# A change to a kernel

A Trainium2 kernel in raw Bass. Each change is traced through the code before it is run; then its result is given, and at the end why.

## The inputs

From the reference program:

~~~python
D_MODEL = 1024
BATCH = 1
SEQ = 1024
DEPTH = 2
SC_GROUPS = 8
SC_GROUP_DIM = 64
SC_WIDTH = SC_GROUPS * SC_GROUP_DIM
CONV_WIDTH = 3
ATT_HEADS = 8
HEAD_DIM = 64
IDX_HEADS = 4
IDX_DIM = 64
TOPK_MAX = 256
Q_BLOCK = 128
ROT_DIM = HEAD_DIM // 4
ROPE_THETA = 500000.0
IDX_SCALE = (IDX_HEADS * IDX_DIM) ** -0.5
ATT_SCALE = HEAD_DIM ** -0.5
SG_GROUPS = 8
SG_GROUP_DIM = 64
SG_WIDTH = SG_GROUPS * SG_GROUP_DIM
SG_CHUNK = 128
GLA_HEADS = 4
GLA_DK = 64
GLA_DV = 128
GLA_RANK = 16
GLA_CHUNK = 64
GATE_NORMALIZER = 16.0
D_FF = 2816
EPS = 1e-6
LN_EPS = 1e-5
N_EVEN = (DEPTH + 1) // 2
N_ODD = DEPTH // 2
EVEN_SIZES = (3 * SC_WIDTH, ATT_HEADS * HEAD_DIM, HEAD_DIM, HEAD_DIM, IDX_HEADS * IDX_DIM, IDX_DIM, IDX_HEADS)
EVEN_COLS = int(sum(EVEN_SIZES))
EVEN_SPLIT = tuple(int(c) for c in np.cumsum(EVEN_SIZES)[:-1])
EVEN_MIX = SC_WIDTH + ATT_HEADS * HEAD_DIM
ODD_COLS = int(sum(ODD_SIZES))
ODD_SPLIT = tuple(int(c) for c in np.cumsum(ODD_SIZES)[:-1])
def setup_inputs(seed: int = 0) -> dict:
    key = jax.random.key(seed)
    ks = iter(jax.random.split(key, 32))
    def nrm(shape, scale):
        return jax.random.normal(next(ks), shape, jnp.float32) * scale
    def gain(shape):
        return 1.0 + nrm(shape, 0.1)
    x = nrm((BATCH, SEQ, D_MODEL), 1.0)
    offsets = jax.random.randint(next(ks), (BATCH, 1), 0, 1024, dtype=jnp.int32)
    positions = jnp.arange(SEQ, dtype=jnp.int32)[None, :] + offsets
    return {
        'x': x,
        'positions': positions,
        'ev_norm': gain((N_EVEN, D_MODEL)),
        'ev_w_in': nrm((N_EVEN, D_MODEL, EVEN_COLS), D_MODEL ** -0.5),
        'sc_conv_w': nrm((N_EVEN, CONV_WIDTH, SC_WIDTH), CONV_WIDTH ** -0.5),
        'q_norm': gain((N_EVEN, HEAD_DIM)),
        'k_norm': gain((N_EVEN, HEAD_DIM)),
        'ev_w_out': nrm((N_EVEN, EVEN_MIX, D_MODEL), EVEN_MIX ** -0.5),
        'od_norm': gain((N_ODD, D_MODEL)),
        'od_w_in': nrm((N_ODD, D_MODEL, ODD_COLS), D_MODEL ** -0.5),
        'sg_ln_g': gain((N_ODD, SG_WIDTH)),
        'sg_ln_b': nrm((N_ODD, SG_WIDTH), 0.1),
        'sg_w': nrm((N_ODD, SG_GROUPS, SG_CHUNK, SG_CHUNK), SG_CHUNK ** -0.5),
        'sg_b': gain((N_ODD, SG_GROUPS, SG_CHUNK)),
        'gla_w_gate': nrm((N_ODD, GLA_RANK, GLA_HEADS * GLA_DK), GLA_RANK ** -0.5),
        'gla_b_gate': nrm((N_ODD, GLA_HEADS * GLA_DK), 0.1),
        'gla_o_norm': gain((N_ODD, GLA_DV)),
        'od_w_out': nrm((N_ODD, ODD_MIX, D_MODEL), ODD_MIX ** -0.5),
        'ffn_norm': gain((DEPTH, D_MODEL)),
        'ffn_w_up': nrm((DEPTH, D_MODEL, 2 * D_FF), D_MODEL ** -0.5),
        'ffn_conv_w': nrm((DEPTH, CONV_WIDTH, 2 * D_FF), CONV_WIDTH ** -0.5),
        'ffn_conv_b': nrm((DEPTH, 2 * D_FF), 0.01),
        'ffn_w_down': nrm((DEPTH, D_FF, D_MODEL), D_FF ** -0.5),
    }
def setup_inputs(seed=0):
    import zlib
    import numpy as np
    out = dict(_drawn_inputs(seed))
    spreads = {}
    factors = {'q_norm': 5.163, 'k_norm': 4.957, 'gla_b_gate': 4.522, 'ffn_conv_b': 6.054}
    for name, (base, spread) in spreads.items():
        noise = np.random.default_rng([zlib.crc32(name.encode()), seed]).standard_normal(out[name].shape)
        drawn = base * np.exp(spread * noise) if base else spread * noise
        out[name] = __import__('jax').numpy.asarray(drawn.astype(out[name].dtype))
    for name, factor in factors.items():
        out[name] = (out[name] * factor).astype(out[name].dtype)
    return out
~~~

## The kernel

This version passes the check below. Parts that the changes do not touch are left out, as marked.

~~~python
from contextlib import ExitStack
import concourse.bass as bass
from concourse import mybir
F32 = mybir.dt.float32
F16 = mybir.dt.float16
I32 = mybir.dt.int32
U8 = mybir.dt.uint8
ALU = mybir.AluOpType
ACT = mybir.ActivationFunctionType
AX_X = mybir.AxisListType.X
P = 128
D = 1024
T = 1024
KT = D // P
NB = T // P
HALF = 512
W_SCALE = 256.0
W_UNSCALE = 1.0 / W_SCALE
EPS = 1e-6
LN_EPS = 1e-5
SC = 512
HEADS, HD = 8, 64
IH = 4
TOPK = 256
ROT = HD // 4
ROPE_THETA = 500000.0
Q0, K0, V0, IQ0, IK0, IW0 = 0, 512, 576, 640, 896, 960
EV_TM = 964
# ... lines 29 to 32 left out
SG, SG_GROUPS = 512, 8
GH, DK, DV, RANK, GC = 4, 64, 128, 16, 64
NCH = T // GC
LEVELS = 6
GATE_NORM = 16.0
# ... lines 38 to 43 stand in the diff
BY_ACT = [7, 6, 2]
SEARCH = BY_DVE + BY_ACT
SIGN_BIT = -2 ** 31
RESOLVE_AT = 1
OUT_AFTER = 4
VEC_ROWS = {"ev_norm": 8, "od_norm": 8, "ffn_norm": 16, "sc_conv": 12, "gate_b": 2, "o_norm": 1}
VEC_AT = {}
_n = 0
for _k, _v in VEC_ROWS.items():
    VEC_AT[_k] = _n
    _n += _v
NVEC = _n
POOL_NORMS = (0, 1, 2, 3)
def build(nc, t, out, stop=None):
    ctx = ExitStack()
    with ctx:
        def sb(name, shape, dt=F32):
            return ctx.enter_context(nc.sbuf_tensor(name, shape, dt))
        def sem(name):
            return ctx.enter_context(nc.semaphore(name))
        ps = ctx.enter_context(nc.psum_tensor("ps", [P, 8, HALF], F32))
        def pair(i):
            return ps[:, 2 * i:2 * i + 2, :].rearrange("p a b -> p (a b)")
        xT = sb("xT", [P, KT, T])
        h_hi = sb("h_hi", [P, KT, T], F16)
        h_lo = sb("h_lo", [P, KT, T], F16)
        stage = sb("stage", [P, 2, 1024])
        w_scaled = sb("w_scaled", [P, 1024])
        w_hi = sb("w_hi", [P, 2, 1024], F16)
        w_lo = sb("w_lo", [P, 2, 1024], F16)
        work = sb("work", [P, 4, T])
        stat = sb("stat", [P, 2, T])
        ssq = stat[:, 0, :]
        rms8 = sb("rms8", [P, NB])
        rms_diag = work[:, 0, :].rearrange("p (b m) -> p b m", m=P)
        normed = work[:, 2:4, :].rearrange("p a (c t) -> p (a c) t", c=2)
        ident = sb("ident", [P, P])
        ident16 = sb("ident16", [P, P], F16)
        ones = sb("ones", [P, P])
        vec = sb("vec", [P, NVEC])
        fvec = sb("fvec", [P, 2, 4 * 2 * FT])
        eps = sb("eps", [P, 2])
        A_WORDS = 23584
        arena = sb("arena", [P, A_WORDS])
        def view(at, shape, dt=F32):
            n = 1
            for s in shape:
                n *= s
            words = n if dt == F32 or dt == I32 else n // 2
            assert at + words <= A_WORDS, (at, words)
            v = arena[:, at:at + words]
            if dt != F32:
                v = v.bitcast(dt)
            if len(shape) == 2:
                v = v.rearrange("p (a b) -> p a b", b=shape[1])
            elif len(shape) == 3:
                v = v.rearrange("p (a b c) -> p a b c", b=shape[1], c=shape[2])
            return v
        x_tok = view(0, [NB, D])
        vrows = view(8192, [P])
        frows = view(8320, [4, P])
# ... lines 105 to 111 left out
        rope_c = view(8736, [NB, ROT])
        rope_s = view(8864, [NB, ROT])
        qk_gain = view(8992, [NH_NORM * HD])
        tw_hi = view(9600, [KT, EV_TM], F16)
        tw_lo = view(9600 + 3856, [KT, EV_TM], F16)
        tm = view(17312, [2, EV_TM])
        tm_split = view(21536, [2, 16, 2 * HD], F16)
        sq9 = view(19752, [NH_NORM * HD])
# ... lines 120 to 128 stand in the diff
        score = [view(8736 + score_at[b], [P * (b + 1)]) for b in range(NB)]
        mix_hi = view(13344, [KT, T], F16)
        mix_lo = view(17440, [KT, T], F16)
        att = view(21536, [2, T])
        pT_hi = stat[:, 0, :].bitcast(F16).rearrange("p (a b) -> p a b", a=2)
        pT_lo = stat[:, 1, :].bitcast(F16).rearrange("p (a b) -> p a b", a=2)
# ... lines 135 to 137 left out
        small = sb("small", [P, 64])
# ... lines 139 to 154 left out
        causal_add = sb("causal_add", [P, P])
# ... lines 156 to 168 left out
        otw_hi, otw_lo = view(13344, [KT, 1024], F16), view(17440, [KT, 1024], F16)
# ... lines 170 to 174 left out
        glr = stat[0:RANK, 0, :]
        keep = stat[:, 1, :]
        level_mask = sb("level_mask", [P, LEVELS + 1, P], mybir.dt.uint8)
        chunk_decay = sb("chunk_decay", [P, 2, NCH])
        gla_rms = sb("gla_rms", [P, GH, NB])
        vstat = sb("vstat", [P, 4, NB])
# ... lines 181 to 192 stand in the diff
        sq_ready, sq_added = sem("sq_ready"), sem("sq_added")
        ssq_summed, rms_ready, rstd_ready = sem("ssq_summed"), sem("rms_ready"), sem("rstd_ready")
        diag_ready, rstd_spread, ssq_clear = sem("diag_ready"), sem("rstd_spread"), sem("ssq_clear")
        hf_ready, hhi_ready, h_ready, h_ready_pool = sem("hf_ready"), sem("hhi_ready"), sem("h_ready"), sem("h_ready_pool")
# ... lines 197 to 199 left out
        rope_step, rope_act = sem("rope_step"), sem("rope_act")
# ... lines 201 to 213 left out
        odd_landed, iota_made, mask_step = sem("odd_landed"), sem("iota_made"), sem("mask_step")
# ... lines 215 to 242 left out
        for name, count, ring in order:
# ... lines 244 to 249 left out
        ev_w_tm = ev_w.rearrange("(k p) c -> p k c", p=P)[:, :, 3 * SC:3 * SC + EV_TM]
# ... lines 251 to 271 left out
        def turned_parts(tile):
            b, h, bank, s0, s1 = tiles[tile]
            if h is None:
                dst = [m[:, 4:8, b * P:(b + 1) * P] for m in (mix_hi, mix_lo)]
            else:
                dst = [m[:, h % 2, s0 * P:s1 * P].rearrange("p (k m) -> p k m", m=P) for m in (pT_hi, pT_lo)]
# ... lines 278 to 280 left out
        def low_by_pool(n, k):
            return n in POOL_NORMS and k in (1, 3, 5)
        def h_parts(n, hf):
            done = [low_by_pool(m, k) for m in range(n + 1) for _ in range(2 if m < n else hf + 1) for k in range(KT)]
            return done.count(False), done.count(True)
        @block.sync
        def _(sp):
            for b in range(NB):
# ... lines 289 to 298 stand in the diff
                        n = unit0[name] + u + i * units_in_body
                        ap, nk = src(i, u)
                        sp.wait_ge(w_split, n - 1)
                        sp.sem_inc(sp_passed, 1)
                        load(ap, u % 2, k_of(stage[:, u % 2, :], nk))
            def ffn_stream(layer):
                up, down = t["ffn_w_up"][layer], t["ffn_w_down"][layer]
                stream(f"up{layer}", 2, FT, lambda i, u: (col_unit(up, i * P + u * D_FF), 8))
# ... lines 307 to 313 left out
            if stop not in ("mix0", "ffn0"):
                for half, name in enumerate(("a", "b")):
                    stream(f"od_r_{name}", 2, 1, lambda i, u: (col_unit(od_w, i * P + (R0 + half * 2 * P + u * P)), 8))
                    for j in range(4):
                        n, k = unit0[f"od_tm_{name}"] + j, 4 * half + j
                        sp.wait_ge(w_split, n - 1)
# ... lines 320 to 325 left out
            for b in range(NB):
                sp.wait_ge(out_act, b + 1)
                sp.wait_ge(out_dve, b + 1)
                sp.dma_start(out[0, b * P:(b + 1) * P, :], x_tok[:, b, :]).then_inc(stored, 16)
# ... lines 330 to 345 stand in the diff
                    pool.dma_start(frows[j * 2 * FT:(j + 1) * 2 * FT, 2 * layer, :], cw[j]).then_inc(small_landed, 16)
                pool.dma_start(frows[0:2 * FT, 2 * layer + 1, :], cw[2]).then_inc(small_landed, 16)
                pool.dma_start(frows[2 * FT:4 * FT, 2 * layer + 1, :],
                               t["ffn_conv_b"][layer].rearrange("(k p) -> k p", p=P)).then_inc(small_landed, 16)
# ... lines 350 to 366 stand in the diff
                    pool.wait_ge(w_split, n)
                if ring is not None:
                    pool.wait_ge(unit_done, ring - 1)
                pool.sem_inc(pool_passed, 1)
                nc.gpsimd.tensor_scalar(scaled, src, W_SCALE, 1.0, ALU.mult, ALU.mult).then_inc(w_parts, 1)
                nc.gpsimd.tensor_scalar(hi, src, W_SCALE, 1.0, ALU.mult, ALU.mult).then_inc(w_parts, 1)
                pool.wait_ge(w_parts, n * 2 + 2)
                nc.gpsimd.tensor_tensor(lo, scaled, hi, ALU.subtract).then_inc(w_split, 1)
# ... lines 375 to 389 left out
            def norm_lows(n):
                for m in range(2 * KT):
                    hf, k = divmod(m, KT)
                    if low_by_pool(n, k):
                        pool.wait_ge(hhi_ready, 16 * n + m + 1)
                        cols = slice(hf * HALF, (hf + 1) * HALF)
                        nc.gpsimd.tensor_tensor(h_lo[:, k, cols], normed[:, m % 4, :], h_hi[:, k, cols],
                                                ALU.subtract).then_inc(h_ready_pool, 1)
# ... lines 398 to 405 stand in the diff
                c, L = SEARCH.index(b), P * (b + 1)
                s, value, capped = score[b], srch[:, S_BACK, c:c + 1], work[:, b % 2, :]
                pool.wait_ge(ranked, b - 1)
                nc.gpsimd.tensor_scalar(s, s, value, -PENALTY, ALU.is_le, ALU.mult).then_inc(pick_step, 1)
                pool.wait_ge(pick_step, 2 * (b - 2) + 1)
                nc.gpsimd.tensor_tensor(s, s, capped[:, 0:L], ALU.add).then_inc(pick_step, 1)
                pool.wait_ge(pick_step, 2 * (b - 2) + 2)
                nc.gpsimd.tensor_tensor(s[:, 1:L], s[:, 1:L], capped[:, 0:L - 1], ALU.subtract).then_inc(picked, 1)
# ... lines 414 to 416 left out
            if stop not in ("mix0", "ffn0"):
# ... lines 418 to 436 left out
                nc.gpsimd.affine_select(out=wmT, in_=wmT, compare_op=ALU.is_ge, fill=0.0, base=0,
                                        pattern=[[0, SG_GROUPS], [1, P]], channel_multiplier=-1).then_inc(wm_ready, 1)
                pool.wait_ge(odd_landed, 16 * 7)
                pool.wait_ge(w_split, unit0["od_tm_b"] + 4)
                hi2, lo2 = gl_hi.rearrange("p k m -> p (k m)"), gl_lo.rearrange("p k m -> p (k m)")
                nc.gpsimd.tensor_scalar(w_scaled[:, 0:P], gl_w, W_SCALE, 1.0, ALU.mult, ALU.mult).then_inc(gl_parts, 1)
                nc.gpsimd.tensor_scalar(hi2, gl_w, W_SCALE, 1.0, ALU.mult, ALU.mult).then_inc(gl_parts, 1)
                pool.wait_ge(gl_parts, 2)
                nc.gpsimd.tensor_tensor(lo2, w_scaled[:, 0:P], hi2, ALU.subtract).then_inc(gl_split, 1)
# ... lines 446 to 448 left out
                def level_and_out_lows():
                    for n in range(2 * LEVELS):
                        pool.wait_ge(lv_hi, n + 1)
                        nc.gpsimd.tensor_tensor(scaled_parts[:, n % 2, 1, :], work[:, 2 + n % 2, :], scaled_parts[:, n % 2, 0, :],
                                                ALU.subtract).then_inc(lv_lo, 1)
                    for h in range(2):
                        pool.wait_ge(go_hi, h + 1)
                        pool.wait_ge(go_done, 2)
                        nc.gpsimd.tensor_tensor(mix_lo[:, 4 + h, :], o_f[:, h, :], mix_hi[:, 4 + h, :],
                                                ALU.subtract).then_inc(go_mix_pool, 1)
                split_section("od_out", 4, 2, peeled=4, after_two=level_and_out_lows)
                if stop != "mix1":
                    ffn_split(1)
        @block.tensor
# ... lines 463 to 494 stand in the diff
                    pe.wait_ge(h_ready_pool, by_pool)
                pe.wait_ge(h_ready, by_dve)
            def three_pass_by_halves(slot, n, out2):
                for hf in range(2):
                    wait_half(n, hf)
                    for k in range(KT):
                        wh = k_of(w_hi[:, slot, :], 8)[:, k, :]
                        wl = k_of(w_lo[:, slot, :], 8)[:, k, :]
                        for pss, (w, a) in enumerate(((wh, h_hi), (wh, h_lo), (wl, h_hi))):
# ... lines 504 to 506 left out
            def three_pass(slot, nk, hi, lo, k0, out2, first, last_unit, operand_waits={}):
# ... lines 508 to 550 left out
            def odd():
# ... lines 552 to 688 left out
                squares_summed(GH - 1)
                rms_spread(GH - 2)
                rms_spread(GH - 1)
# ... lines 692 to 704 stand in the diff
                            last = mm(pair(par)[:, c0:c1], lhs, w[:, k, c0:c1],
                                      start=(k == 0 and a is h_hi and w is tw_hi), stop=(k == KT - 1 and a is h_lo))
                last.then_inc(tm_done, 1)
            def tm_turn(par, made, evicted):
                pe.wait_ge(tm_low, made)
                if evicted is not None:
                    pe.wait_ge(tm_evict_act, evicted)
                    pe.wait_ge(tm_evict_dve, evicted)
                for j in range(16):
                    last = tr(ps[:, 4 + j // 8, :].bitcast(F16)[:, j % 8 * P:(j % 8 + 1) * P], tm_split[:, par, j, :],
                              ident16[:])
# ... lines 716 to 721 stand in the diff
                tm_project(i * 2 + 2, 0, i * 2 + 1)
                tm_turn(1, i * 2 + 2, i * 2 + 1)
                tm_project(i * 2 + 3, 1, i * 2 + 2)
# ... lines 725 to 739 left out
            with pe.Fori(0, 2) as i:
                for ti in range(2):
                    tile = i * 2 + ti
                    for g in range(3):
                        unit = unit0["ev_sc"] + i * 6 + 3 * ti + g
                        pe.wait_ge((a_cg, a_prod, a_f)[g], tile + 1)
                        pe.wait_ge(w_split, unit + 1)
# ... lines 747 to 759 left out
            def turn(b, h):
# ... lines 761 to 764 left out
                for tile in head_tiles[b, h]:
# ... lines 766 to 768 left out
                    for s in range(s0, s1):
                        src = o_tok[:, s * P:(s + 1) * P] if h is None else att[:, h % 2, s * P:(s + 1) * P]
# ... lines 771 to 806 left out
            for b in range(NB):
                for g in range(2):
# ... lines 809 to 811 left out
                    for j in range(4):
                        k = 4 * g + j
                        last = tr(ps[:, n % 8, j * P:(j + 1) * P], xT[:, k, b * P:(b + 1) * P], ident[:])
                    last.then_inc(out_turned, 1)
        @block.scalar
        def _(act):
# ... lines 818 to 846 stand in the diff
                act.wait_ge(tm_done, done)
                if free is not None:
                    act.wait_ge(tm_low, free)
                A(tm[:, par, :], pair(par)[:, 0:EV_TM], ACT.Copy, scale=W_UNSCALE).then_inc(tm_copied, 1)
            def tm_rms(par, b1):
                act.wait_ge(tm_step, b1 * TM_STEPS - (TM_STEPS - 2))
                A(rms9[:, par, 0:9], small[:, 16 * par:16 * par + 9], ACT.Sqrt, bias=eps[:, 0:1],
                  scale=1.0 / HD).then_inc(rms9_ready, 1)
            def tm_hi(par, roped, turned):
# ... lines 856 to 862 left out
                A(split_keys(par)[:, :, 0], doubled(par), ACT.Copy).then_inc(tm_high, 1)
            def tm_evict(b, turned):
                act.wait_ge(tm_turned, turned)
                after_register_wait()
                A(q_st[:, :, bass.ds(b * P, P)], ps[:, 4, :].bitcast(F16).rearrange("p (k m) -> p k m", m=P),
                  ACT.Copy).then_inc(tm_evict_act, 1)
# ... lines 869 to 894 left out
            def mixer_a(i):
# ... lines 896 to 900 left out
                A(work[:, 2, :], work[:, 1, :], ACT.Copy,
                  scale=vec[:, VEC_AT["sc_conv"] + 8 + i:VEC_AT["sc_conv"] + 9 + i]).then_inc(a_tap, 1)
                act.wait_ge(a_f, i + 3)
                A(mix_hi[:, i, :], work[:, 1, :], ACT.Copy).then_inc(a_hi, 1)
            def count_bits(first, n):
                with act.Fori(0, n) as i:
                    act.wait_ge(cand_ready, i + (first + 1))
                    for j, b in enumerate(BY_ACT):
                        c = len(BY_DVE) + j
                        ins = A(signs[j], score[b][:], ACT.Sign, bias=srch[:, S_CAND, c:c + 1],
                                accum_out=srch[:, S_COUNT, c:c + 1])
# ... lines 912 to 922 left out
            for n in range(HEADS * NB + 1):
                b, h = divmod(n, HEADS)
                if n < HEADS * NB:
                    act.wait_ge(masked_max, n + 1)
                    A(att[:, h % 2, 0:P * (b + 1)], att[:, h % 2, 0:P * (b + 1)], ACT.Exp, bias=low2[:, h % 2:h % 2 + 1], scale=-1.0,
                      accum_out=sums[:, b % 2, h:h + 1]).then_inc(exp_done, 1)
# ... lines 929 to 943 left out
            def ffn(layer):
                norm(1 + 2 * layer)
                c0 = FT * layer
                with act.Fori(0, FT // 2) as i:
                    for fi in range(2):
                        f = i * 2 + fi
                        for g in range(2):
# ... lines 951 to 954 left out
                            A(work[:, 2 * fi + g, :], pair(2 * fi + g), ACT.Identity,
                              bias=fvec[:, layer, bass.ds(f + (6 + g) * FT, 1)],
# ... lines 957 to 962 left out
            def odd():
# ... lines 964 to 970 left out
                def tm(b, par, b1):
                    act.wait_ge(otm_done, b1)
                    after_register_wait()
                    A(vv[:, bass.ds(b, 1), :].rearrange("p a c -> p (a c)"), ps[:, 2 * par, :], ACT.Gelu, scale=W_UNSCALE,
                      accum_out=vstat[:, 0, bass.ds(b, 1)]).then_inc(otm_gelu, 1)
                    A(gv[:, bass.ds(b, 1), :].rearrange("p a c -> p (a c)"), ps[:, 2 * par + 1, :], ACT.Copy,
                      scale=W_UNSCALE).then_inc(otm_copied, 1)
# ... lines 978 to 980 left out
                    A(work[:, par, 0:SG], vv[:, bass.ds(b, 1), :].rearrange("p a c -> p (a c)"), ACT.Square,
                      accum_out=vstat[:, 2, bass.ds(b, 1)]).then_inc(otm_sq, 1)
# ... lines 983 to 1010 left out
                G = 1.0 / GATE_NORM
                for p in range(2):
# ... lines 1013 to 1015 left out
                    A(chunk_decay[:, p, :], cum[:, p, :].rearrange("p (n c) -> p n c", c=GC)[:, :, GC - 1], ACT.Exp,
                      scale=G).then_inc(decay_ready, 1)
# ... lines 1018 to 1064 left out
            for b in range(NB):
                act.wait_ge(out_turned, 2 * b + 1)
                A(x_tok[:, b, 0:512], ps[:, (2 * b) % 8, :], ACT.Copy).then_inc(out_act, 1)
        @block.vector
        def _(dve):
            V = nc.vector
            V.memset(ones[:], 1.0).then_inc(dve_filled, 1)
            V.memset(eps[:, 0:1], EPS).then_inc(dve_filled, 1)
            V.memset(eps[:, 1:2], LN_EPS).then_inc(dve_filled, 1)
# ... lines 1074 to 1081 stand in the diff
                mask_steps[0] += 1
                dve.wait_ge(mask_step, mask_steps[0])
            dve.wait_ge(consts_made, 1)
            V.tensor_copy(ident16[:], ident[:]).then_inc(dve_filled, 1)
            dve.wait_ge(iota_made, 2)
            ms(V.tensor_tensor(iota_x, iota_i, iota_j, ALU.bitwise_xor))
            ms(V.tensor_tensor(iota_g, iota_i, iota_j, ALU.is_gt))
            ms(V.tensor_scalar(level_mask[:, 0, :], iota_x, 0.0, None, ALU.is_equal))
            ms(V.tensor_tensor(iota_g, iota_x, iota_g, ALU.mult))
            for lv in range(1, LEVELS + 1):
                size = float(GC >> (lv - 1))
# ... lines 1093 to 1108 stand in the diff
                V.tensor_tensor(ssq, ssq, work[:, src, :], ALU.add).then_inc(sq_added, 1)
            def norm(n, gain):
                dve.wait_ge(rms_ready, n + 1)
                V.reciprocal(rms8[:], rms8[:]).then_inc(rstd_ready, 1)
                dve.wait_ge(rstd_ready, n + 1)
                for hf in range(2):
                    V.tensor_tensor(rms_diag[:, 4 * hf:4 * hf + 4, :], ident[:].unsqueeze(1).broadcast_to([P, 4, P]),
                                    rms8[:, 4 * hf:4 * hf + 4].unsqueeze(2).broadcast_to([P, 4, P]),
                                    ALU.mult).then_inc(diag_ready, 1)
                def low(m):
                    hf, k = divmod(m, KT)
                    if not low_by_pool(n, k):
                        dve.wait_ge(hhi_ready, 16 * n + m + 1)
                        cols = slice(hf * HALF, (hf + 1) * HALF)
                        V.tensor_tensor(h_lo[:, k, cols], normed[:, m % 4, :], h_hi[:, k, cols], ALU.subtract).then_inc(h_ready, 1)
                def slot_free(m):
                    by_dve, by_pool = h_parts(n, m // KT)
                    rest = [low_by_pool(n, k) for k in range(m % KT + 1, KT)]
                    if low_by_pool(n, m % KT):
                        dve.wait_ge(h_ready_pool, by_pool - rest.count(True))
                    else:
                        dve.wait_ge(h_ready, by_dve - rest.count(False))
                for m in range(2 * KT):
                    hf, k = divmod(m, KT)
                    if k == 0:
                        dve.wait_ge(rstd_spread, 2 * n + hf + 1)
                    if m >= 4:
                        slot_free(m - 4)
                    V.scalar_tensor_tensor(out=normed[:, m % 4, :], in0=xT[:, k, hf * HALF:(hf + 1) * HALF],
                                           scalar=vec[:, gain + k:gain + k + 1], in1=ps[:, 7 - hf, :], op0=ALU.mult,
                                           op1=ALU.mult).then_inc(hf_ready, 1)
                    if m >= 1:
                        low(m - 1)
                low(2 * KT - 1)
# ... lines 1143 to 1185 stand in the diff
            for half in range(2):
                V.tensor_copy(rope_c[:, :, 8 * half:8 * half + 8], cos3).then_inc(rope_act, 1)
                V.tensor_scalar(rope_s[:, :, 8 * half:8 * half + 8], sin3, -1.0 if half == 0 else 1.0, None,
                                ALU.mult).then_inc(rope_act, 1)
            dve.wait_ge(rope_act, 6)
            def tm_block(b, par, b1):
                cur = tm[:, par, :]
                at = [b1 * TM_STEPS - TM_STEPS]
                def st(ins):
                    ins.then_inc(tm_step, 1)
                    at[0] = at[0] + 1
                    dve.wait_ge(tm_step, at[0])
# ... lines 1198 to 1273 left out
            def count(row, b, c, op=ALU.is_ge, last=0):
                return V.tensor_scalar(flags[SEARCH.index(b)][last], score[b][:], srch[:, row, c:c + 1], None, op,
                                       ALU.add, accum_out=srch[:, S_COUNT, c:c + 1])
            def search_begin():
# ... lines 1278 to 1282 left out
                for c, b in enumerate(SEARCH):
                    ins = count(S_V, b, c)
# ... lines 1285 to 1291 left out
            def search_bits(first, n):
                base = steps[0]
# ... lines 1294 to 1559 left out
                    V.scalar_tensor_tensor(out=o_f[:, h, :], in0=pair(h), scalar=vec[:, VEC_AT["o_norm"]:VEC_AT["o_norm"] + 1],
                                           in1=(r01, r23)[h // 2][:, h % 2, :], op0=ALU.mult,
                                           op1=ALU.mult).then_inc(go_gated, 1)
# ... lines 1563 to 1622 left out
~~~

## The check

Each version is built for the chip and then run in the instruction-level simulator with its race detector on. The run must end, and the outputs must be finite and agree with the reference within bounds. A version can fail by a data race, a semaphore race, a deadlock, NaN or inf, wrong values, a read of memory that it has not written, or a refusal by the build. The simulator fills memory that was never written with NaN and refuses most reads of bytes that still belong to an earlier tile.

## Change 1, to the kernel above

~~~diff
--- before.py
+++ after.py
@@ -38,6 +38,7 @@
 D_FF = 2816
 FT = D_FF // P
 TM_STEPS = 15
+ROPE_STEPS = 20
 CAUSAL_FILL = -3.0e38
 PENALTY = 2.0 ** 100
 BY_DVE = [5, 4, 3]
@@ -120,9 +121,13 @@
         rot_a = view(20328, [NH_NORM, ROT])
         rot_b = view(20472, [NH_NORM, ROT])
         rms9 = view(20616, [2, 16])
-        ang = view(20700, [12, NB * 8])
-        pos_i = view(21500, [NB], I32)
-        freq = view(21520, [8])
+        ang = stat[:, 1, 0:96 * NB].rearrange("p (a b) -> p a b", b=NB * 8)
+        pos_i = stat[:, 1, 96 * NB:97 * NB].bitcast(I32)
+        freq = stat[:, 1, 97 * NB:97 * NB + 8]
+        TW_RAW = [None, None] + [17312 + EV_TM * i for i in range(KT - 2)]
+        tw_raw = [stage[:, 0, 0:EV_TM], stage[:, 1, 0:EV_TM]] + [view(at, [EV_TM]) for at in TW_RAW[2:]]
+        TW_BY_DVE = (1, 3, 5, 7)
+        TW_BY_POOL = (0, 2, 4, 6)
         score_at = [0]
         for b in range(NB):
             score_at.append(score_at[-1] + P * (b + 1))
@@ -181,12 +186,13 @@
         iota_i, iota_j = view(21536, [P], I32), view(21664, [P], I32)
         iota_x, iota_g, iota_t = view(21792, [P], I32), view(21920, [P]), view(22048, [P])
         x_landed = [sem(f"x_landed{b}") for b in range(NB)]
-        small_landed = sem("small_landed")
+        small_landed, pos_landed, vec_landed = sem("small_landed"), sem("pos_landed"), sem("vec_landed")
+        tw_hi_made = sem("tw_hi_made")
+        tw_split_pool, tw_split_dve = sem("tw_split_pool"), sem("tw_split_dve")
         fill_made, dve_filled = sem("fill_made"), sem("dve_filled")
         consts_made = sem("consts_made")
-        pool_passed, act_passed = sem("pool_passed"), sem("act_passed")
-        sp_passed, dve_passed = sem("sp_passed"), sem("dve_passed")
-        x_turned, x_evict_act, x_evict_dve = sem("x_turned"), sem("x_evict_act"), sem("x_evict_dve")
+        pool_passed = act_passed = sp_passed = dve_passed = sem("passed")
+        x_turned, x_evict = sem("x_turned"), sem("x_evict")
         vec_turned, vec_ready = sem("vec_turned"), sem("vec_ready")
         w_landed = [sem("w_landed0"), sem("w_landed1")]
         w_parts, w_split, unit_done = sem("w_parts"), sem("w_split"), sem("unit_done")
@@ -289,10 +295,22 @@
                 sp.dma_start(x_tok[:, b, :], t["x"][0, b * P:(b + 1) * P, :]).then_inc(x_landed[b], 16)
             def load(src, slot, dst):
                 sp.dma_start(dst, src).then_inc(w_landed[slot], 16)
+            at = VEC_AT
+            for name, src in (
+                ("ev_norm", t["ev_norm"].rearrange("a (k p) -> (a k) p", p=P)),
+                ("od_norm", t["od_norm"].rearrange("a (k p) -> (a k) p", p=P)),
+                ("ffn_norm", t["ffn_norm"].rearrange("a (k p) -> (a k) p", p=P)),
+                ("sc_conv", t["sc_conv_w"][0].rearrange("j (k p) -> (j k) p", p=P)),
+                ("gate_b", t["gla_b_gate"].rearrange("a (k p) -> (a k) p", p=P)),
+                ("o_norm", t["gla_o_norm"]),
+            ):
+                sp.dma_start(vrows[at[name]:at[name] + VEC_ROWS[name], :], src).then_inc(vec_landed, 16)
             for k in range(KT):
-                if k >= 2:
-                    sp.wait_ge(w_split, k - 1)
-                load(ev_w_tm[:, k, :], k % 2, stage[:, k % 2, 0:EV_TM])
+                sp.wait_ge(x_landed[k], 16)
+                sp.dma_start(tw_raw[k], ev_w_tm[:, k, :]).then_inc(x_landed[k], 16)
+            for slot in range(2):
+                sp.sem_inc(w_landed[slot], 16 * KT // 2)
+            sp.wait_ge(w_split, KT)
             def stream(name, units_in_body, bodies, src):
                 with sp.Fori(0, bodies) as i:
                     for u in range(units_in_body):
@@ -330,16 +348,17 @@
             sp.wait_ge(stored, 16 * NB)
         @block.gpsimd
         def _(pool):
-            at = VEC_AT
-            for name, src in (
-                ("ev_norm", t["ev_norm"].rearrange("a (k p) -> (a k) p", p=P)),
-                ("od_norm", t["od_norm"].rearrange("a (k p) -> (a k) p", p=P)),
-                ("ffn_norm", t["ffn_norm"].rearrange("a (k p) -> (a k) p", p=P)),
-                ("sc_conv", t["sc_conv_w"][0].rearrange("j (k p) -> (j k) p", p=P)),
-                ("gate_b", t["gla_b_gate"].rearrange("a (k p) -> (a k) p", p=P)),
-                ("o_norm", t["gla_o_norm"]),
-            ):
-                pool.dma_start(vrows[at[name]:at[name] + VEC_ROWS[name], :], src).then_inc(small_landed, 16)
+            nc.gpsimd.memset(ident[:], 0.0).then_inc(fill_made, 1)
+            nc.gpsimd.memset(causal_add[:], 0.0).then_inc(fill_made, 1)
+            nc.gpsimd.iota(iota_i, pattern=[[1, P]], base=0, channel_multiplier=0).then_inc(iota_made, 1)
+            nc.gpsimd.iota(iota_j, pattern=[[0, P]], base=0, channel_multiplier=1).then_inc(iota_made, 1)
+            pool.wait_ge(fill_made, 2)
+            nc.gpsimd.affine_select(out=ident[:], in_=ident[:], compare_op=ALU.not_equal, fill=1.0, base=0,
+                                    pattern=[[-1, P]], channel_multiplier=1).then_inc(consts_made, 1)
+            nc.gpsimd.affine_select(out=causal_add[:], in_=causal_add[:], compare_op=ALU.is_ge, fill=CAUSAL_FILL, base=0,
+                                    pattern=[[-1, P]], channel_multiplier=1).then_inc(consts_made, 1)
+            pool.dma_start(pos_i, t["positions"].rearrange("a (b p) -> p (a b)", p=P),
+                           allow_slow_non_contiguous=True).then_inc(pos_landed, 16)
             for layer in range(2):
                 cw = t["ffn_conv_w"][layer].rearrange("j (k p) -> j k p", p=P)
                 for j in range(2):
@@ -350,17 +369,36 @@
             pool.dma_start(qk_gain[:, 0:HEADS * HD].rearrange("p (h d) -> p h d", d=HD),
                            t["q_norm"][0].partition_broadcast(P).unsqueeze(1).broadcast_to([P, HEADS, HD])).then_inc(small_landed, 16)
             pool.dma_start(qk_gain[:, HEADS * HD:], t["k_norm"][0].partition_broadcast(P)).then_inc(small_landed, 16)
-            pool.dma_start(pos_i, t["positions"].rearrange("a (b p) -> p (a b)", p=P),
-                           allow_slow_non_contiguous=True).then_inc(small_landed, 16)
-            nc.gpsimd.memset(ident[:], 0.0).then_inc(fill_made, 1)
-            nc.gpsimd.memset(causal_add[:], 0.0).then_inc(fill_made, 1)
-            pool.wait_ge(fill_made, 2)
-            nc.gpsimd.affine_select(out=ident[:], in_=ident[:], compare_op=ALU.not_equal, fill=1.0, base=0,
-                                    pattern=[[-1, P]], channel_multiplier=1).then_inc(consts_made, 1)
-            nc.gpsimd.affine_select(out=causal_add[:], in_=causal_add[:], compare_op=ALU.is_ge, fill=CAUSAL_FILL, base=0,
-                                    pattern=[[-1, P]], channel_multiplier=1).then_inc(consts_made, 1)
-            nc.gpsimd.iota(iota_i, pattern=[[1, P]], base=0, channel_multiplier=0).then_inc(iota_made, 1)
-            nc.gpsimd.iota(iota_j, pattern=[[0, P]], base=0, channel_multiplier=1).then_inc(iota_made, 1)
+            for i in range(8):
+                nc.gpsimd.memset(freq[:, i:i + 1], ROPE_THETA ** (-2.0 * i / ROT)).then_inc(fill_made, 1)
+            TWO_PI_HI, TWO_PI_MID, TWO_PI_LO = 6.28125, 0.0019350051879882812, 3.01991598e-07
+            ROUND = 12582912.0
+            G = nc.gpsimd
+            steps = [0]
+            def rs(ins):
+                ins.then_inc(rope_step, 1)
+                steps[0] += 1
+                pool.wait_ge(rope_step, steps[0])
+            pool.wait_ge(pos_landed, 16)
+            pool.wait_ge(fill_made, 10)
+            rs(G.tensor_copy(ang[:, 0, 0:NB], pos_i))
+            rs(G.tensor_tensor(ang[:, 1, :].rearrange("p (b i) -> p b i", i=8), freq.unsqueeze(1).broadcast_to([P, NB, 8]),
+                               ang[:, 0, 0:NB].unsqueeze(2).broadcast_to([P, NB, 8]), ALU.mult))
+            rs(G.tensor_scalar(ang[:, 2, :], ang[:, 1, :], 0.15915494309189535, ROUND, ALU.mult, ALU.add))
+            rs(G.tensor_scalar(ang[:, 3, :], ang[:, 1, :], 0.15915494309189535, 0.25, ALU.mult, ALU.add))
+            rs(G.tensor_scalar(ang[:, 2, :], ang[:, 2, :], -ROUND, 0.0, ALU.add, ALU.add))
+            rs(G.tensor_scalar(ang[:, 3, :], ang[:, 3, :], ROUND, -ROUND, ALU.add, ALU.add))
+            for src, dst in ((2, 4), (3, 5)):
+                rs(G.tensor_scalar(ang[:, 6, :], ang[:, src, :], -TWO_PI_HI, 1.0, ALU.mult, ALU.mult))
+                rs(G.tensor_tensor(ang[:, dst, :], ang[:, 6, :], ang[:, 1, :], ALU.add))
+                rs(G.tensor_scalar(ang[:, 6, :], ang[:, src, :], -TWO_PI_MID, 1.0, ALU.mult, ALU.mult))
+                rs(G.tensor_tensor(ang[:, dst, :], ang[:, 6, :], ang[:, dst, :], ALU.add))
+                rs(G.tensor_scalar(ang[:, 6, :], ang[:, src, :], -TWO_PI_LO, 1.0, ALU.mult, ALU.mult))
+                rs(G.tensor_tensor(ang[:, dst, :], ang[:, 6, :], ang[:, dst, :], ALU.add))
+            PI = 3.1415925
+            rs(G.tensor_scalar(ang[:, 8, :], ang[:, 4, :], -PI, PI, ALU.max, ALU.min))
+            rs(G.tensor_scalar(ang[:, 9, :], ang[:, 5, :], 1.5707963267948966, PI, ALU.add, ALU.min))
+            assert steps[0] == ROPE_STEPS, steps
             def split(n, slot, src, scaled, hi, lo, ring=None):
                 pool.wait_ge(w_landed[slot], n * 8 + (16 - 8 * slot))
                 if not (isinstance(n, int) and n == 0):
@@ -398,8 +436,16 @@
             def ffn_split(layer):
                 split_section(f"up{layer}", 4, FT // 2, peeled=4, after_two=lambda: norm_lows(1 + 2 * layer))
                 split_section(f"down{layer}", 6, 4, lambda u: DOWN_K[u % 3][1] * P)
-            for k in range(KT):
-                split(k, k % 2, stage[:, k % 2, 0:EV_TM], w_scaled[:, 0:EV_TM], tw_hi[:, k, :], tw_lo[:, k, :])
+            for i, k in enumerate(TW_BY_POOL):
+                pool.wait_ge(x_landed[k], 32)
+                if i:
+                    pool.wait_ge(tw_split_pool, i)
+                nc.gpsimd.tensor_scalar(w_scaled[:, 0:EV_TM], tw_raw[k], W_SCALE, 1.0, ALU.mult, ALU.mult).then_inc(w_parts, 2)
+                nc.gpsimd.tensor_scalar(tw_hi[:, k, :], tw_raw[k], W_SCALE, 1.0, ALU.mult, ALU.mult).then_inc(w_parts, 2)
+                pool.wait_ge(w_parts, 4 * i + 4)
+                nc.gpsimd.tensor_tensor(tw_lo[:, k, :], w_scaled[:, 0:EV_TM], tw_hi[:, k, :], ALU.subtract).then_inc(tw_split_pool, 1)
+            pool.wait_ge(tw_split_pool, len(TW_BY_POOL))
+            pool.sem_inc(w_split, len(TW_BY_POOL))
             norm_lows(0)
             split_section("ev_sc", 6, 2, peeled=6)
             for b in range(2, NB):
@@ -463,32 +509,40 @@
         def _(pe):
             mm, tr = nc.tensor.matmul, nc.tensor.transpose
             pe.wait_ge(consts_made, 2)
-            pe.wait_ge(small_landed, 16 * 17)
-            tr(ps[:, 7, 0:NVEC], vrows[0:NVEC, :], ident[0:NVEC, 0:NVEC])
-            for q in range(4):
-                last = tr(ps[:, 6, q * 4 * FT:(q + 1) * 4 * FT], frows[0:4 * FT, q, :], ident[0:4 * FT, 0:4 * FT])
-            last.then_inc(vec_turned, 1)
             for b in range(NB):
                 pe.wait_ge(x_landed[b], 16)
                 for g in range(2):
                     n = 2 * b + g
-                    if n in (6, 7):
-                        pe.wait_ge(vec_ready, 2)
-                    if n >= 8:
-                        pe.wait_ge((x_evict_act, x_evict_dve)[g], b - 3)
+                    if n >= 4:
+                        pe.wait_ge(x_evict, n - 3)
                     for j in range(4):
                         k = 4 * g + j
-                        last = tr(ps[:, n % 8, j * P:(j + 1) * P], x_tok[:, b, k * P:(k + 1) * P], ident[:])
+                        last = tr(ps[:, n % 4, j * P:(j + 1) * P], x_tok[:, b, k * P:(k + 1) * P], ident[:])
                     last.then_inc(x_turned, 1)
+            pe.wait_ge(vec_landed, 16 * 6)
+            pe.wait_ge(small_landed, 16 * 10)
+            tr(ps[:, 5, 0:NVEC], vrows[0:NVEC, :], ident[0:NVEC, 0:NVEC])
+            for q in range(4):
+                last = tr(ps[:, 4, q * 4 * FT:(q + 1) * 4 * FT], frows[0:4 * FT, q, :], ident[0:4 * FT, 0:4 * FT])
+            last.then_inc(vec_turned, 1)
+            def spread(n):
+                for hf in range(2):
+                    pe.wait_ge(diag_ready, 2 * n + hf + 1)
+                    mm(ps[:, 7 - hf, :], ones[:], rms_diag[:, 4 * hf:4 * hf + 4, :], start=True,
+                       stop=True).then_inc(rstd_spread, 1)
             def norm(n):
                 pe.wait_ge(sq_added, 8 * (n + 1))
                 for b in range(NB):
                     last = mm(ps[:, 6, b:b + 1], ssq[:, b * P:(b + 1) * P], ones[:, 0:1], start=True, stop=True)
                 last.then_inc(ssq_summed, 1)
-                for hf in range(2):
-                    pe.wait_ge(diag_ready, 2 * n + hf + 1)
-                    mm(ps[:, 7 - hf, :], ones[:], rms_diag[:, 4 * hf:4 * hf + 4, :], start=True,
-                       stop=True).then_inc(rstd_spread, 1)
+                spread(n)
+            def wait_tile(n, hf, k):
+                upto = [low_by_pool(n, k) for m in range(hf) for k in range(KT)] + [low_by_pool(n, j) for j in range(k + 1)]
+                before = h_parts(n - 1, 1) if n else (0, 0)
+                if low_by_pool(n, k):
+                    pe.wait_ge(h_ready_pool, before[1] + upto.count(True))
+                else:
+                    pe.wait_ge(h_ready, before[0] + upto.count(False))
             def wait_half(n, hf):
                 by_dve, by_pool = h_parts(n, hf)
                 if by_pool:
@@ -692,13 +746,17 @@
                 pe.wait_ge(sg_mix, 4)
                 pe.wait_ge(go_mix_pool, 2)
                 out_projection("od_out", 16, mix_hi, mix_lo, [(0, 8)], {6: (go_mix, 1), 7: (go_mix, 2)})
-            norm(0)
-            wait_half(0, 0)
-            pe.wait_ge(w_split, 8)
+            spread(0)
             def tm_project(b, par, wait):
                 if wait is not None:
                     pe.wait_ge(tm_copied, wait)
                 for k in range(KT):
+                    if par == 0 and wait is None:
+                        wait_tile(0, 0, k)
+                        if k in TW_BY_DVE:
+                            pe.wait_ge(tw_split_dve, TW_BY_DVE.index(k) + 1)
+                        else:
+                            pe.wait_ge(tw_split_pool, TW_BY_POOL.index(k) + 1)
                     for a, w in ((h_hi, tw_hi), (h_hi, tw_lo), (h_lo, tw_hi)):
                         lhs = a[:, k, bass.ds(b * P, P)]
                         for c0, c1 in ((0, HALF), (HALF, EV_TM)):
@@ -716,6 +774,7 @@
                 last.then_inc(tm_turned, 1)
             tm_project(0, 0, None)
             tm_project(1, 1, None)
+            pe.wait_ge(vec_ready, 2)
             tm_turn(0, 1, None)
             wait_half(0, 1)
             with pe.Fori(0, 3) as i:
@@ -818,29 +877,27 @@
             A = nc.scalar.activation
             def after_register_wait():
                 act.sem_inc(act_passed, 1)
-            act.wait_ge(vec_turned, 1)
-            A(vec[:], ps[:, 7, 0:NVEC], ACT.Copy).then_inc(vec_ready, 1)
             for b in range(NB):
-                act.wait_ge(x_turned, 2 * b + 1)
-                A(xT[:, 0:4, b * P:(b + 1) * P], ps[:, (2 * b) % 8, :].rearrange("p (k m) -> p k m", m=P),
-                  ACT.Copy).then_inc(x_evict_act, 1)
-            def square(k, n, dst):
-                A(work[:, dst, :], xT[:, k, :], ACT.Square).then_inc(sq_ready, 1)
+                act.wait_ge(x_landed[b], 16)
+                if b >= 2:
+                    act.wait_ge(sq_ready, b - 1)
+                A(work[:, 2 + b % 2, :], x_tok[:, b, :], ACT.Square, accum_out=rms8[:, b:b + 1]).then_inc(sq_ready, 1)
             def norm(n):
-                act.wait_ge(ssq_summed, n + 1)
-                A(rms8[:], ps[:, 6, 0:NB], ACT.Sqrt, bias=eps[:, 0:1], scale=1.0 / D).then_inc(rms_ready, 1)
+                if n == 0:
+                    act.wait_ge(sq_ready, NB)
+                    A(rms8[:], rms8[:], ACT.Sqrt, bias=eps[:, 0:1], scale=1.0 / D).then_inc(rms_ready, 1)
+                    act.wait_ge(vec_turned, 1)
+                    A(vec[:], ps[:, 5, 0:NVEC], ACT.Copy).then_inc(vec_ready, 1)
+                else:
+                    act.wait_ge(ssq_summed, n)
+                    A(rms8[:], ps[:, 6, 0:NB], ACT.Sqrt, bias=eps[:, 0:1], scale=1.0 / D).then_inc(rms_ready, 1)
                 for m in range(2 * KT):
                     hf, k = divmod(m, KT)
                     act.wait_ge(hf_ready, 16 * n + m + 1)
                     A(h_hi[:, k, hf * HALF:(hf + 1) * HALF], normed[:, m % 4, :], ACT.Copy).then_inc(hhi_ready, 1)
-            act.wait_ge(x_evict_act, NB)
-            act.wait_ge(x_evict_dve, NB)
-            for k in range(KT):
-                if k >= 2:
-                    act.wait_ge(sq_added, k - 1)
-                square(k, 0, k % 2)
+            act.wait_ge(dve_filled, 4)
             norm(0)
-            act.wait_ge(rope_step, 21)
+            act.wait_ge(rope_step, ROPE_STEPS)
             A(ang[:, 10, :], ang[:, 8, :], ACT.Sin).then_inc(rope_act, 1)
             A(ang[:, 11, :], ang[:, 9, :], ACT.Sin).then_inc(rope_act, 1)
             def tm_copy(par, done, free):
@@ -1074,8 +1131,7 @@
             V.memset(ssq, 0.0).then_inc(dve_filled, 1)
             V.memset(small[:, 56:57], 0.0).then_inc(hid_done, 2)
             V.memset(small[:, 57:58], 0.0).then_inc(conv_done, 4)
-            for i in range(8):
-                V.memset(freq[:, i:i + 1], ROPE_THETA ** (-2.0 * i / ROT)).then_inc(dve_filled, 1)
+            V.memset(small[:, 63:64], 0.0).then_inc(sq_added, 8)
             mask_steps = [0]
             def ms(ins):
                 ins.then_inc(mask_step, 1)
@@ -1093,16 +1149,17 @@
                 ms(V.tensor_scalar(iota_t, iota_g, size / 2, None, ALU.is_ge))
                 ms(V.scalar_tensor_tensor(out=level_mask[:, lv, :], in0=iota_g, scalar=size, in1=iota_t,
                                           op0=ALU.is_lt, op1=ALU.mult))
-            dve.wait_ge(vec_turned, 1)
-            for layer in range(2):
-                src = ps[:, 6, layer * 176:(layer + 1) * 176]
-                V.tensor_scalar(fvec[:, layer, 0:6 * FT], src[:, 0:6 * FT], W_UNSCALE, None, ALU.mult).then_inc(dve_filled, 1)
-                last = V.tensor_copy(fvec[:, layer, 6 * FT:8 * FT], src[:, 6 * FT:8 * FT])
-            last.then_inc(vec_ready, 1)
-            for b in range(NB):
-                dve.wait_ge(x_turned, 2 * b + 2)
-                V.tensor_copy(xT[:, 4:8, b * P:(b + 1) * P],
-                              ps[:, (2 * b + 1) % 8, :].rearrange("p (k m) -> p k m", m=P)).then_inc(x_evict_dve, 1)
+            for n in range(2 * NB):
+                b, g = divmod(n, 2)
+                dve.wait_ge(x_turned, n + 1)
+                V.tensor_copy(xT[:, 4 * g:4 * g + 4, b * P:(b + 1) * P],
+                              ps[:, n % 4, :].rearrange("p (k m) -> p k m", m=P)).then_inc(x_evict, 1)
+            for i, k in enumerate(TW_BY_DVE):
+                dve.wait_ge(x_landed[k], 32)
+                V.tensor_scalar(tw_hi[:, k, :], tw_raw[k], W_SCALE, None, ALU.mult).then_inc(tw_hi_made, 1)
+                dve.wait_ge(tw_hi_made, i + 1)
+                V.scalar_tensor_tensor(out=tw_lo[:, k, :], in0=tw_raw[k], scalar=W_SCALE, in1=tw_hi[:, k, :], op0=ALU.mult,
+                                       op1=ALU.subtract).then_inc(tw_split_dve, 1)
             def add_square(value, src):
                 dve.wait_ge(sq_ready, value)
                 dve.wait_ge(sq_added, value - 1)
@@ -1143,43 +1200,20 @@
                 if n == 1:
                     V.memset(ssq, 0.0).then_inc(ssq_clear, 1)
                     dve.wait_ge(ssq_clear, 1)
-            dve.wait_ge(dve_filled, 15)
+            dve.wait_ge(vec_turned, 1)
+            for layer in range(2):
+                src = ps[:, 4, layer * 176:(layer + 1) * 176]
+                V.tensor_scalar(fvec[:, layer, 0:6 * FT], src[:, 0:6 * FT], W_UNSCALE, None, ALU.mult).then_inc(dve_filled, 1)
+                last = V.tensor_copy(fvec[:, layer, 6 * FT:8 * FT], src[:, 6 * FT:8 * FT])
+            last.then_inc(vec_ready, 1)
+            dve.wait_ge(dve_filled, 7)
             dve.wait_ge(vec_ready, 2)
-            dve.wait_ge(x_evict_dve, NB)
-            dve.wait_ge(sq_ready, 1)
-            V.tensor_copy(ssq, work[:, 0, :]).then_inc(sq_added, 1)
-            for k in range(1, KT):
-                add_square(k + 1, k % 2)
+            dve.wait_ge(x_evict, 2 * NB)
             norm(0, VEC_AT["ev_norm"])
-            TWO_PI_HI, TWO_PI_MID, TWO_PI_LO = 6.28125, 0.0019350051879882812, 3.01991598e-07
-            ROUND = 12582912.0
+            dve.wait_ge(tw_split_dve, len(TW_BY_DVE))
+            dve.sem_inc(w_split, len(TW_BY_DVE))
             steps = [0]
-            def rs(ins):
-                ins.then_inc(rope_step, 1)
-                steps[0] += 1
-                dve.wait_ge(rope_step, steps[0])
-            dve.wait_ge(small_landed, 16 * 17)
-            rs(V.tensor_copy(ang[:, 0, 0:NB], pos_i))
-            for b in range(NB):
-                ins = V.tensor_scalar(ang[:, 1, 8 * b:8 * b + 8], freq[:], ang[:, 0, b:b + 1], None, ALU.mult)
-                rs(ins)
-            rs(V.tensor_scalar(ang[:, 2, :], ang[:, 1, :], 0.15915494309189535, ROUND, ALU.mult, ALU.add))
-            rs(V.tensor_scalar(ang[:, 2, :], ang[:, 2, :], -ROUND, None, ALU.add))
-            rs(V.tensor_scalar(ang[:, 3, :], ang[:, 1, :], 0.15915494309189535, 0.25, ALU.mult, ALU.add))
-            rs(V.tensor_scalar(ang[:, 3, :], ang[:, 3, :], ROUND, -ROUND, ALU.add, ALU.add))
-            for src, dst in ((2, 4), (3, 5)):
-                rs(V.scalar_tensor_tensor(out=ang[:, dst, :], in0=ang[:, src, :], scalar=-TWO_PI_HI, in1=ang[:, 1, :],
-                                          op0=ALU.mult, op1=ALU.add))
-                rs(V.scalar_tensor_tensor(out=ang[:, dst, :], in0=ang[:, src, :], scalar=-TWO_PI_MID, in1=ang[:, dst, :],
-                                          op0=ALU.mult, op1=ALU.add))
-            PI = 3.1415925
-            rs(V.scalar_tensor_tensor(out=ang[:, 6, :], in0=ang[:, 2, :], scalar=-TWO_PI_LO, in1=ang[:, 4, :],
-                                      op0=ALU.mult, op1=ALU.add))
-            rs(V.scalar_tensor_tensor(out=ang[:, 7, :], in0=ang[:, 3, :], scalar=-TWO_PI_LO, in1=ang[:, 5, :],
-                                      op0=ALU.mult, op1=ALU.add))
-            rs(V.tensor_scalar(ang[:, 8, :], ang[:, 6, :], -PI, PI, ALU.max, ALU.min))
-            rs(V.tensor_scalar(ang[:, 9, :], ang[:, 7, :], 1.5707963267948966, PI, ALU.add, ALU.min))
-            assert steps[0] == 21, steps
+            dve.wait_ge(small_landed, 16 * 10)
             dve.wait_ge(rope_act, 2)
             sin3 = ang[:, 10, :].rearrange("p (b i) -> p b i", i=8)
             cos3 = ang[:, 11, :].rearrange("p (b i) -> p b i", i=8)
~~~

### Trace

1. Hunks in order.
- Constants: `ROPE_STEPS = 20` is added.
- Views: `ang`, `pos_i` and `freq` move to `stat[:, 1, ...]`. `tw_raw` gets eight buffers, and the split goes to DVE for odd k and Pool for even k.
- Semaphores: `pos_landed`, `vec_landed`, `tw_hi_made`, `tw_split_pool` and `tw_split_dve` are new, the `passed` names are merged, and there is one `x_evict`.
- SP: the `vrows` loads move in. All eight weight loads go to `tw_raw` after `x_landed[k]`, then come `sem_inc(w_landed)` and the `w_split` wait.
- Pool: constants and iotas come first, then the positions DMA, the rope chain and four splits.
- PE: x turns use banks 0-3, vectors use banks 4/5, and `spread(0)` replaces `norm(0)`. There are per-k waits and a `vec_ready` wait.
- ACT: squares with an accumulator go into `rms8`, and the `vec` copy moves.
- DVE: a dummy `sq_added` increment, all x evictions, four splits and later `fvec` copies. The rope chain is removed.

2. `small_landed`: formerly 6 vector loads + 8 `frows` loads + 2 gain loads + 1 position load = 17. Now it is 8 + 2 = 10, which matches `16 * 10`. `vec_landed` gets 6 loads against `16 * 6`, and `pos_landed` gets one.

3. `dve_filled`: `ones`, two `eps` and `ssq` make 4, `ident16` makes 5 and two `fvec` scalings make 7. The old total was 4 + 8 `freq` + 1 + 2 = 15. ACT's wait for 4 precedes its use of `eps`, and the DVE fills precede `ident16` on that queue.

4. Rope count: one copy, one product, four rounding operations, 2 × 6 reduction operations and two clamps give 20. `fill_made` gets 2 + 8 = 10. Each `rs` waits for completion, which Pool needs between these dependent operations. The operands are all SBUF, so Pool may use them. `stat[:, 1]` holds 768 + 8 + 8 = 784 of 1024 words, while `ssq` is `stat[:, 0]`, so the early memset is disjoint.

5. Could x eviction collide in PSUM? PE writes n = 0..3 freely. At n = 4 it waits `x_evict >= 1`, and at n = 15 it waits 12, which frees bank 3 after n = 11. DVE evicts n in order. Vectors use banks 4 and 5. ACT reads bank 5 and DVE bank 4, and `tm_turn(0, ...)` reuses both only after `pe.wait_ge(vec_ready, 2)`. Broadcasts use banks 7 and 6. `tm_project(0, ...)` reuses banks 0/1 after `wait_tile`, whose source DVE work follows `dve.wait_ge(x_evict, 2 * NB)`. These uses are ordered.

6. Does the direct norm agree? `x_tok[:, b, :]` has tokens on partitions, so `accum_out=rms8[:, b:b + 1]` is the sum of squares for each token. Sqrt with 1/D follows `sq_ready >= 8`. Scratch slots 2/3 alternate: b = 2 waits 1, b = 7 waits 6. `normed` overwrites them only after `rms_ready`. The Sqrt increments `rms_ready` to 1, and later norms use `ssq_summed >= n`, matching the missing PE sum for norm 0. The dummy `sq_added` adds the 8 that later totals expect.

7. Could waits cycle at start? ACT needs `vec_turned` for `vec`. PE supplies it after x turns, which need only DVE evictions. DVE splits need SP loads, which need only x loads. Pool's rope needs its position DMA. DVE then supplies `vec_ready`, and ACT the other increment. No cycle appears in these lines.

8. Split totals: Pool increments `w_parts` by 2 + 2 for four tiles, giving 16 as the old eight tiles did, and waits 4, 8, 12, 16. Each engine adds 4 to `w_split`, so SP's wait of 8 requires both. SP adds 64 to each `w_landed`, preserving the unit arithmetic. `x_landed[k] >= 32` requires the second load, which was issued only after the first reached 16.

9. Where do the six arena loads land? Starts are 17312, 18276, 19240, 20204, 21168 and 22132, each 964 words long.
- k = 6 covers 21168..22132.
- k = 7 covers 22132..23096.

The unchanged line `iota_i, iota_j = view(21536, [P], I32), view(21664, [P], I32)` places 21536..21792 in k = 6. `iota_x` is 21792..21920, `iota_g` 21920..22048, and `iota_t` 22048..22176. All but the last 44 words of `iota_t` are inside k = 6, and those 44 are inside k = 7.

10. Is that overlap closed by a wait? Pool writes `iota_i` and `iota_j` at the start. DVE then runs its `ms` chain through them, with reads and writes up to level 6. SP runs x loads and vector loads, then `sp.wait_ge(x_landed[k], 16)` and `sp.dma_start(tw_raw[k], ...)`. For k = 6 that semaphore reports only the x load of block 6. The x loads wait on no engine. SP waits on none of `iota_made`, `mask_step`, `consts_made` or `x_evict` before these DMAs.

11. Could another edge help? DVE's `dve.wait_ge(x_landed[k], 32)` orders the load before the split, and comes after the mask chain. It does not hold back issue of the load. SP's `w_split >= 8` comes after all eight loads. The loads may start late because eight x blocks travel first, but DMA duration is no ordering. So both the Pool iota writes and the DVE mask accesses are unordered with the k = 6 write, and `iota_t` also with k = 7.

12. Other overlaps: k = 2 and 3 lie over `tm`, but ACT's copy waits `tm_done`, after PE has waited on every tile split. `rope_c` overlaps the tail of `frows` at 8736..8832, but DVE writes it after `vec_turned`. `tw_raw[0]` and `[1]` in `stage` are reloaded only after `w_split >= 8`.

13. The counts and PSUM reuse close. The iota scratch against the new raw weight loads does not: the bytes overlap and no semaphore path joins the engines to the DMA. Late DMA timing may keep values intact in a run, but the race detector should report the unordered accesses first. The forecast is a data race at the k = 6 load.

Verdict before the run: it fails with a data race (chance of passing: 13 in 100).

### Result

The version failed with a data race.

~~~text
RaceCondition: Single-core race (core 0)
WRITE(arena) without proper synchronization with prior op READ(arena) which is DVE instruction #10, but this WRITE is only synchronized with DVE instructions through #0. The current op is SDMA packets on HWDGE queue of SP (qSPDynamicHW) engines 0,1,2,3,4,5,6,7,8,9,10,11,12,13,14,15 (#20 on engine 0).
Prior Instruction I-9117 : DVE TensorTensor wait:S[mask_step]>=1 out=[dt.float32@arena_set+21920:[[23584, 128], [1, 128]]] in=[dt.int32@arena_set+21536:[[23584, 128], [1, 128]], dt.int32@arena_set+21664:[[23584, 128], [1, 128]]] op=AluOpType.is_gt  update:S[mask_step]++1
Current Instruction I-79 :  SP DMACopy wait:S[x_landed6]>=16 out=[dt.float32@arena_set+21168:[[23584, 128], [1, 964]]] in=[dt.float32@in_ev_w_in_dram_set+1921536:[[2500, 128], [1, 964]]] queue=qSPDynamicHW mode=Copy oob_is_err=True cce_op=AluOpType.bypass single_packet=False ant_dge_precooked=True  update:S[x_landed6]+=16
~~~

## Trying a fix

Steps 9 to 11 found this. I-79 is SP's k = 6 load into 21168..22132; I-9117 is the `is_gt` of the mask chain, reading 21536 and 21664. DVE synchronization through #0 confirms that no DVE wait reaches SP. It must wait for all sixteen `mask_step` increments.

~~~diff
--- before.py
+++ after.py
@@ -308,4 +308,6 @@
             for k in range(KT):
                 sp.wait_ge(x_landed[k], 16)
+                if k == 6:
+                    sp.wait_ge(mask_step, 4 + 2 * LEVELS)
                 sp.dma_start(tw_raw[k], ev_w_tm[:, k, :]).then_inc(x_landed[k], 16)
             for slot in range(2):
~~~

The chain has 4 + 2 * 6 = 16 steps. DVE starts it after both iotas, so the wait orders Pool's writes and every scratch access before loads 6 and 7. The chain needs only Pool's early constants, so no cycle arises. Loads 2 to 5 end at 21168, below the scratch. The remaining risk is a second fault in this large change, for instance in left-out uses of `stat` or the merged `passed` semaphore. Chance of passing: 77 in 100.

The patched version passed the check.

The run confirms that the wait removes the reported race and that no second fault showed; the patched version was not run on a chip. The patch cures the fault. All sixteen steps are needed, because the last level still reads `iota_g`, inside the k = 6 range. It gives up any overlap of loads 6 and 7 with the mask chain. A wait before the whole SP loop would also serve, but would hold loads 0 to 5 too.

## Why change 1 failed

Two accesses to the same bytes from different queues, at least one of them a write, need a semaphore path. The rule comes from the message and from the Trainium skill's architecture page, which calls unsynchronised concurrent access a real hazard. Before the change these eight weight loads went to `stage`, so none of them touched the iota words. On a chip, an early DMA could give wrong masks, and mask writes after it could spoil the raw weights; not run.

The trace in hindsight. The forecast was right. Steps 9 to 11 decided it. Recounting the semaphore totals (10 small loads, 7 fills, 20 rope steps, 16 `w_parts`) and the 44 words of `iota_t` in k = 7 gives the same numbers. The message names only one of the unordered pairs: Pool's iota writes against the k = 6 load, and `iota_t` against k = 7, follow from the code. The patched version orders both, since DVE starts the mask chain after both iotas and SP issues load 7 after load 6. Step 7 says too little where it has the x turns need only DVE evictions: they also wait on `consts_made` and `x_landed`, and neither wait closes a cycle.

To carry over. When a change gives DMA loads new addresses in a shared arena, compare each range with every other view of that arena, the short-lived setup scratch included, and find the semaphore path from that scratch's last access to the queue that issues the load.
